# Differential and forgetting attention, product-key experts, then adaptively modulated mixers and FFNs

A Trainium2 kernel in Tile, and a series of changes to it. Each change is traced through the code, then its result is given.

The first stage runs `mixer1` and `peer` per layer on `X`; the second stage runs modulated mixers and feed-forward blocks on `XT`. Most weights arrive by DMA in three `raw` slots, are split by the scalar engine and one elementwise engine into `hi` and `lo`, and are multiplied in three passes on the tensor engine. Tag `A` has four one-bank PSUM slots for the whole kernel, and each phase adds its own PSUM pool. In `peer`, `acc` takes four tiles of tag `A` for the 64 pairs of the main loop. The modulation columns `self.mods` are produced by 36 `ada_block` calls, 18 per layer, popped in order from `ada_todo`; the framework derives slots and semaphore waits from the reads and writes.

## The inputs

The reference program's inputs, by name, type and shape:

~~~text
x: float32 [1, 256, 1024]
norm1_g: float32 [2, 1024]
w_in: float32 [2, 1024, 5128]
b_forget: float32 [2, 8]
diff_lambda: float32 [2, 4, 64]
diff_subln_g: float32 [2, 128]
w_diff_o: float32 [2, 512, 1024]
w_fox_o: float32 [2, 512, 1024]
w_out: float32 [2, 1024, 1024]
norm2_g: float32 [2, 1024]
w_query: float32 [2, 1024, 2048]
sub_keys: float32 [2, 2, 128, 128]
expert_u: float32 [2, 16384, 1024]
expert_v: float32 [2, 16384, 1024]
rel_bias: float32 [32, 4]
final_norm_g: float32 [1024]
c_2: float32 [1, 1024]
ctx_2: float32 [1, 256, 1024]
c_ctx_2: float32 [1024]
ada_w_2: float32 [2, 1024, 9216]
ada_b_2: float32 [2, 9216]
norm_g_2: float32 [2, 3, 1024]
ffn_w_gate_2: float32 [2, 2, 1024, 2816]
ffn_w_up_2: float32 [2, 2, 1024, 2816]
ffn_w_down_2: float32 [2, 2, 2816, 1024]
ab_w_in_2: float32 [1, 1024, 2048]
ab_rpb_2: float32 [1, 8, 15, 31]
ab_w_out_2: float32 [1, 1024, 1024]
mla_w_in_2: float32 [1, 1024, 576]
mla_g_q_2: float32 [1, 384]
mla_g_kv_2: float32 [1, 128]
mla_w_uq_2: float32 [1, 384, 1536]
mla_w_uk_2: float32 [1, 128, 1024]
mla_w_uv_2: float32 [1, 128, 1024]
mla_w_o_2: float32 [1, 1024, 1024]
final_g_2: float32 [1024]
~~~

## The kernel

This version passes the check below. Parts that the changes do not touch are left out, as marked.

~~~python
import math
from contextlib import ExitStack
import concourse.bass as bass
import concourse.tile as tile
from concourse import mybir
F32 = mybir.dt.float32
F32R = mybir.dt.float32r
U32 = mybir.dt.uint32
AF = mybir.ActivationFunctionType
ALU = mybir.AluOpType
AX = mybir.AxisListType
NEG = -1.0e30
EPS = 1e-6
DEPTH = 2
DFF_CH = 22
ADA = dict(gate=5, norm2=0, na=9, ffn=3, mixe=3)
AHEAD, NAT, NAT0 = 17, 15, 10
SMB, SBB, PSM = 4, 4, (2, 1, 1)
MIXSPLIT = lambda nc, i: None
class Emit:
    def __init__(self, tc, ctx, a):
        self.tc, self.nc, self.ctx, self.a = tc, tc.nc, ctx, a
        nc = self.nc
        self.const = ctx.enter_context(tc.tile_pool(name="const", bufs=1))
        self.ring = ctx.enter_context(tc.tile_pool(name="ring", bufs=1))
        self.ps = ctx.enter_context(tc.tile_pool(name="psum", bufs=4, space=bass.MemoryType.PSUM))
        self.small = ctx.enter_context(tc.tile_pool(name="small", bufs=4))
    def sec(self, n):
        pass
    def phase_psum(self, es, name, **bufs):
        self.pp = es.enter_context(self.tc.tile_pool(name="ps_" + name, bufs=1, space=bass.MemoryType.PSUM,
                                                     reuse_waits="tile"))
        self.pbufs = bufs
    def psum(self, shape, tag):
        return self.pp.tile(shape, F32, tag=tag, name=tag, bufs=self.pbufs[tag])
    def psg(self, shape):
        return self.ps.tile(shape, F32, tag="A", name="A")
    def load(self, src, n):
        raw = self.ring.tile([128, 2048], F32, tag="raw", name="raw", bufs=3)
        self.nc.sync.dma_start(raw[:, :n], src)
        return raw
    def split(self, raw, n, eng=None):
        nc = self.nc
        hi = self.ring.tile([128, 2048], F32R, tag="hi", name="hi", bufs=2)
        lo = self.ring.tile([128, 2048], F32R, tag="lo", name="lo", bufs=2)
        for o in range(0, n, 1024):
            c = slice(o, min(n, o + 1024))
            nc.scalar.activation(hi[:, c], raw[:, c], AF.Copy)
            e = eng[o // 1024] if isinstance(eng, tuple) else eng or nc.vector
            e.tensor_tensor(lo[:, c], raw[:, c], hi[:, c].bitcast(F32), op=ALU.subtract)
        return hi, lo
    def weights(self, src, n, eng=None):
        return self.split(self.load(src, n), n, eng)
    def mm3(self, out, l, r, first, last):
        nc = self.nc
        nc.tensor.matmul(out, l[0], r[0], start=first, stop=False)
        nc.tensor.matmul(out, l[0], r[1], start=False, stop=False)
        nc.tensor.matmul(out, l[1], r[0], start=False, stop=last)
    def hilo(self, hi, lo, src):
        self.nc.scalar.activation(hi, src, AF.Copy)
        self.nc.vector.tensor_tensor(lo, src, hi.bitcast(F32), op=ALU.subtract)
    def rstd(self, ss, n, d):
        nc = self.nc
        m = self.small.tile([128, n], F32, tag="rm%d" % n, name="rm")
        nc.vector.tensor_scalar(m, ss, 1.0 / d, EPS, op0=ALU.mult, op1=ALU.add)
        r = self.small.tile([128, n], F32, tag="rr%d" % n, name="rr")
        nc.gpsimd.tensor_tensor(r, m, self.mhalf[:, :n], op=ALU.pow)
        return r
    def gbcast(self, pool, src, n, tag):
        t = pool.tile([128, n], F32, tag=tag, name=tag)
        self.nc.gpsimd.dma_start(t, src.partition_broadcast(128))
        return t
    def constants(self):
        nc, a, c = self.nc, self.a, self.const
        kp = c.tile([128, 364], F32, name="kpack")
# ... lines 76 to 83 left out
        self.iota = c.tile([128, 128], F32, name="iota")
        nc.gpsimd.iota(self.iota, pattern=[[1, 128]], base=0, channel_multiplier=0,
                       allow_small_or_imprecise_dtypes=True)
        self.ones = c.tile([128, 128], F32, name="ones")
        nc.vector.memset(self.ones, 1.0)
        self.mhalf = c.tile([128, 8], F32, name="mhalf")
        nc.vector.memset(self.mhalf, -0.5)
        self.mods = [c.tile([128, 72, 2], F32, name="mods%d" % l) for l in range(DEPTH)]
    def norm_tok(self, pool, X, g, hT, raw=None):
        nc = self.nc
        xg, dg = {}, []
        for tb in range(2):
            ss = []
            for b in range(2):
                c = slice(512 * b, 512 * b + 512)
                junk = pool.tile([128, 512], F32, tag="nsqj", name="nsqj", bufs=2)
                s_ = self.small.tile([128, 1], F32, tag="ss%d" % b, name="ss")
                nc.scalar.activation(junk, X[:, tb, c], AF.Square, accum_out=s_)
                ss.append(s_)
                xg[tb, b] = pool.tile([128, 512], F32, tag="njunk", name="xg", bufs=4)
                nc.vector.tensor_tensor(xg[tb, b], X[:, tb, c], g[:, c], op=ALU.mult)
            m0 = self.small.tile([128, 1], F32, tag="nm0", name="nm0")
            nc.vector.tensor_scalar(m0, ss[0], 1.0 / 1024, EPS, op0=ALU.mult, op1=ALU.add)
            m = self.small.tile([128, 1], F32, tag="nm1", name="nm1")
            nc.vector.tensor_scalar(m, ss[1], 1.0 / 1024, m0, op0=ALU.mult, op1=ALU.add)
            r = self.small.tile([128, 1], F32, tag="nr1", name="nr1")
            nc.gpsimd.tensor_tensor(r, m, self.mhalf[:, :1], op=ALU.pow)
            d = pool.tile([128, 128], F32, tag="ndiag", name="ndiag", bufs=2)
            nc.vector.tensor_scalar(d, self.ident, r, None, op0=ALU.mult)
            dg.append(d)
        for b in range(2):
            for tb in range(2):
                p = self.psg([128, 4, 128])
                for q in range(4):
                    nc.tensor.matmul(p[:, q, :], xg[tb, b][:, 128 * q:128 * q + 128], dg[tb], start=True, stop=True)
# ... lines 119 to 123 left out
    def ada_setup(self):
        nc, a, c = self.nc, self.a, self.const
        self.ada_todo = [(l, nb) for l in range(DEPTH) for nb in range(18)]
        self.sc = c.tile([128, 8, 32], F32, name="adasc")
        nc.vector.memset(self.sc, 0.0)
        nc.scalar.activation(self.sc[:, :, 0:2], self.cv, AF.Silu)
    def ada(self, n):
        for _ in range(min(n, len(self.ada_todo))):
            self.ada_block(*self.ada_todo.pop(0))
    def ada_block(self, l, nb):
        nc, a = self.nc, self.a
        p = self.psg([128, 512])
        for kh in range(2):
            w = self.load(a["ada_w"][l, nb, kh], 2048)
            for cidx in range(4):
                nc.tensor.matmul(p[32 * cidx:32 * cidx + 32, :], self.sc[:, 4 * kh + cidx, :],
                                 w[:, 512 * cidx:512 * cidx + 512], start=kh == 0, stop=kh == 1,
                                 tile_position=(0, 32 * cidx))
        e = self.small.tile([128, 512], F32, tag="adae", name="adae", bufs=2)
        nc.scalar.activation(e, p, AF.Copy)
        p2 = self.psg([128, 4, 2])
        for q in range(4):
            nc.tensor.matmul(p2[:, q, :], e[:, 128 * q:128 * q + 128], self.adasel, start=True, stop=True)
        nc.vector.tensor_tensor(self.mods[l][:, 4 * nb:4 * nb + 4, :], p2,
                                self.adab[:, l, 4 * nb:4 * nb + 4].unsqueeze(2).to_broadcast([128, 4, 2]),
                                op=ALU.add)
    def softmax_rows(self, pool, ps, mask, nk, tag):
        nc = self.nc
        sb = pool.tile([128, 256], F32, tag=tag, name="sb", bufs=SBB)
        mx = pool.tile([128, 1], F32, tag="mx", name="mx", bufs=SMB)
        nc.vector.tensor_tensor_reduce(sb[:, :nk], ps, mask, 1.0, -3.0e38, ALU.add, ALU.max, mx)
        nm = pool.tile([128, 1], F32, tag="nm", name="nm", bufs=SMB)
        nc.vector.tensor_scalar(nm, mx, -1.0, None, op0=ALU.mult)
        s = pool.tile([128, 1], F32, tag="sm", name="sm", bufs=SMB)
        nc.scalar.activation(sb[:, :nk], sb[:, :nk], AF.Exp, bias=nm, accum_out=s)
        r = pool.tile([128, 1], F32, tag="sr", name="sr", bufs=SMB)
        nc.vector.reciprocal(r, s)
        return sb, r
    def mixer1(self, l, X):
        nc, a, tc = self.nc, self.a, self.tc
        lam_init = 0.8 - 0.6 * math.exp(-0.3 * l)
        with ExitStack() as es:
            P = es.enter_context(tc.tile_pool(name="mix%d" % l, bufs=1, reuse_waits="tile"))
            self.phase_psum(es, "mix%d" % l, S=PSM[0], T=PSM[1], Y=PSM[2])
            row = P.tile([128, 1424], F32, name="row")
            (nc.sync if l == 0 else nc.gpsimd).dma_start(row, a["mixrow"][l].partition_broadcast(128))
            g1, lam, subg, bfb = row[:, 0:1024], row[:, 1024:1280], row[:, 1280:1408], row[:, 1408:1424]
            pack = P.tile([128, 2560], F32, name="pack")
            nc.gpsimd.dma_start(pack, a["mixpack"][l])
            biasd = pack[:, 0:1536].rearrange("p (h k) -> p h k", h=4)
            maskf = pack[:, 1536:1920]
            tri = pack[:, 1920:2432].rearrange("p (b k) -> p b k", b=2)
            wffr = pack[:, 2432:2560].rearrange("p (k n) -> p k n", k=8)
            hT = (P.tile([128, 8, 256], F32R, name="hTh"), P.tile([128, 8, 256], F32R, name="hTl"))
            self.sec("m1norm")
            self.norm_tok(P, X, g1, hT)
            lp = P.tile([128, 2, 64], F32, name="lp")
            lv = lam.rearrange("p (a b d) -> p a b d", a=2, b=2)
            nc.vector.tensor_tensor(lp, lv[:, :, 0, :], lv[:, :, 1, :], op=ALU.mult)
            ls2 = P.tile([128, 2], F32, name="ls2")
            nc.vector.tensor_reduce(ls2, lp, axis=AX.X, op=ALU.add)
            nc.scalar.activation(ls2, ls2, AF.Exp)
            nlam = P.tile([128, 1], F32, name="nlam")
# ... lines 187 to 189 left out
            def fm_pair(i):
                w = self.weights(a["w_in_fm"][l, i], 2048, MIXSPLIT(nc, i))
                p = self.psg([128, 2, 256])
                for c in range(2):
                    for k in range(8):
                        o = (c * 8 + k) * 128
                        self.mm3(p[:, c, :], (w[0][:, o:o + 128], w[1][:, o:o + 128]),
                                 (hT[0][:, k, :], hT[1][:, k, :]), k == 0, k == 7)
                return p
            def tm_block(i):
                ps = [self.psg([128, 512]) for _ in range(2)]
                for kh in range(2):
                    w = self.weights(a["w_in_tm"][l, 2 * i + kh], 2048, MIXSPLIT(nc, 4 * i))
                    for tb in range(2):
                        for k4 in range(4):
                            k = 4 * kh + k4
                            ts = slice(128 * tb, 128 * tb + 128)
                            ws = slice(512 * k4, 512 * k4 + 512)
                            self.mm3(ps[tb], (hT[0][:, k, ts], hT[1][:, k, ts]), (w[0][:, ws], w[1][:, ws]),
                                     k == 0, k == 7)
                return ps
            qk = {}
            for nm in ("d", "f"):
                qT = P.tile([128, 4, 256], F32, name="qT" + nm)
                kP = P.tile([128, 4, 2, 256], F32, name="kP" + nm)
                nc.gpsimd.memset(kP[64:128, :, 0, :], 0.0)
                nc.gpsimd.memset(kP[0:64, :, 1, :], 0.0)
                qk[nm] = (qT, kP)
            vtok = {nm: P.tile([128, 2, 512], F32, name="v" + nm) for nm in ("d", "f")}
# ... lines 219 to 233 left out
            wffh = P.tile([128, 8, 16], F32R, name="wffh")
            wffl = P.tile([128, 8, 16], F32R, name="wffl")
# ... lines 236 to 243 left out
            z = P.tile(sh, F32, name="fz")
            nc.vector.tensor_tensor(z, pf, bfb.unsqueeze(1).to_broadcast(sh), op=ALU.add)
            az = P.tile(sh, F32, name="faz")
            nc.vector.scalar_tensor_tensor(az, z, -1.0, z, op0=ALU.mult, op1=ALU.max)
            ez = P.tile(sh, F32, name="fez")
            nc.scalar.activation(ez, az, AF.Exp, scale=-1.0)
            u1 = P.tile(sh, F32, name="fu1")
            nc.vector.tensor_scalar(u1, ez, 1.0, None, op0=ALU.add)
            d1 = P.tile(sh, F32, name="fd1")
            nc.vector.tensor_scalar(d1, u1, -1.0, None, op0=ALU.add)
            nc.vector.tensor_tensor(d1, ez, d1, op=ALU.subtract)
            ru = P.tile(sh, F32, name="fru")
            nc.vector.reciprocal(ru, u1)
            nc.vector.tensor_tensor(d1, d1, ru, op=ALU.mult)
            lu = P.tile(sh, F32, name="flu")
            nc.scalar.activation(lu, u1, AF.Ln)
            nc.vector.tensor_tensor(lu, lu, d1, op=ALU.add)
            lsg = P.tile([128, 2, 128], F32, name="flsg")
# ... lines 262 to 266 left out
            cT = P.tile([128, 256], F32, name="fcT")
            nc.scalar.activation(cT, pc, AF.Copy)
            yf = (P.tile([128, 4, 256], F32R, name="yfh"), P.tile([128, 4, 256], F32R, name="yfl"))
            yd = (P.tile([128, 4, 256], F32R, name="ydh"), P.tile([128, 4, 256], F32R, name="ydl"))
            self.sec("diff")
            qT, kP = qk["d"]
            for tb in range(2):
# ... lines 274 to 276 left out
                for h in range(4):
# ... lines 278 to 284 left out
                    nr = P.tile([128, 1], F32, tag="nr", name="nr", bufs=SMB)
# ... lines 286 to 293 left out
                    wT = P.tile([128, 2, 128], F32, tag="wT", name="wT", bufs=4)
# ... lines 295 to 298 left out
                o = P.tile([128, 4, 128], F32, tag="njunk", name="do", bufs=4)
                nc.scalar.activation(o, po, AF.Copy)
                sq = P.tile([128, 4, 128], F32, tag="njunk", name="dsq", bufs=4)
                nc.vector.tensor_tensor(sq, o, o, op=ALU.mult)
                ss = self.small.tile([128, 4], F32, tag="ss4", name="ss4")
# ... lines 304 to 314 left out
            for tb in range(2):
# ... lines 316 to 319 left out
                for h in range(8):
                    p = self.psum([128, 256], "S")
                    dl = P.tile([128, 128], F32, tag="fdl", name="fdl", bufs=3)
                    nc.vector.tensor_scalar(dl, cT[:, ts], self.fsel[:, 0:1], self.fsel[:, 2 + h:3 + h],
                                            op0=ALU.mult, op1=ALU.add)
                    dr = P.tile([128, 256], F32, tag="fdr", name="fdr", bufs=3)
# ... lines 326 to 334 left out
                    wT = P.tile([128, 2, 128], F32, tag="wT", name="wT", bufs=4)
# ... lines 336 to 342 left out
            gab = P.tile([128, 16, 256], F32, name="gab")
            for i in range(8):
                p = fm_pair(8 + i)
                nc.vector.tensor_copy(gab[:, 2 * i:2 * i + 2, :], p)
                if i >= 8 - ADA["gate"]:
                    self.ada(1)
            for i in range(4):
                nc.scalar.activation(gab[:, 4 * i:4 * i + 4, :], gab[:, 4 * i:4 * i + 4, :], AF.Sigmoid)
            self.sec("do")
            mg = (P.tile([128, 8, 256], F32R, name="hTh"), P.tile([128, 8, 256], F32R, name="hTl"))
            td = P.tile([128, 8, 256], F32, name="kPd")
            for j, (nm, y) in enumerate((("w_do", yd), ("w_fo", yf))):
                for half in range(2):
                    w = self.weights(a[nm][l, half], 2048)
                    for q in range(0, 4, 2):
                        m = 4 * half + q
                        p = self.psg([128, 2, 256])
                        for z in range(2):
                            for k in range(4):
# ... lines 362 to 366 left out
                        else:
                            t = P.tile([128, 2, 256], F32, tag="mt", name="mt", bufs=2)
# ... lines 369 to 372 left out
            for dh in range(2):
                ps = [self.psg([128, 512]) for _ in range(2)]
                for kh in range(2):
                    w = self.weights(a["w_out"][l, 2 * dh + kh], 2048)
                    for tb in range(2):
                        ts = slice(128 * tb, 128 * tb + 128)
                        for k4 in range(4):
                            k = 4 * kh + k4
                            ws = slice(512 * k4, 512 * k4 + 512)
                            self.mm3(ps[tb], (mg[0][:, k, ts], mg[1][:, k, ts]), (w[0][:, ws], w[1][:, ws]),
                                     k == 0, k == 7)
                for tb in range(2):
                    xs = X[:, tb, 512 * dh:512 * dh + 512]
                    nc.vector.tensor_tensor(xs, ps[tb], xs, op=ALU.add)
    def peer(self, l, X, native_pairs, ahead):
        nc, a, tc = self.nc, self.a, self.tc
        with ExitStack() as es:
            P = es.enter_context(tc.tile_pool(name="peer%d" % l, bufs=1, reuse_waits="tile"))
            self.phase_psum(es, "peer%d" % l, S=1, T=1, U=2)
            hT = (P.tile([128, 8, 256], F32R, name="phTh"), P.tile([128, 8, 256], F32R, name="phTl"))
            idxT = P.tile([128, 3, 256], F32, name="idxT")
            def u_pair(pi):
                raw = self.load(a["expert_u"][l, pi], 2048)
                p = self.psum([128, 2, 256], "U")
                nat = pi < native_pairs
                if not nat:
                    w = self.split(raw, 2048)
                for c in range(2):
                    for k in range(8):
                        o = (c * 8 + k) * 128
                        if nat:
                            nc.tensor.matmul(p[:, c, :], raw[:, o:o + 128], hF[:, k, :], start=k == 0, stop=k == 7)
                        else:
                            self.mm3(p[:, c, :], (w[0][:, o:o + 128], w[1][:, o:o + 128]),
                                     (hT[0][:, k, :], hT[1][:, k, :]), k == 0, k == 7)
                act = P.tile([128, 2, 256], F32, tag="act", name="act", bufs=ahead)
                nc.scalar.activation(act, p, AF.Gelu)
                return act
            acts = {}
            hF = P.tile([128, 8, 256], F32, name="phF")
            with ExitStack() as es2:
                Q = es2.enter_context(tc.tile_pool(name="topk%d" % l, bufs=1, reuse_waits="tile"))
                g2 = self.gbcast(Q, a["norm2_g"][l], 1024, "g2")
                skT = Q.tile([128, 2, 128], F32, name="skT")
                nc.gpsimd.dma_start(skT, a["sub_keysT"][l])
                self.sec("norm2")
                self.norm_tok(Q, X, g2, hT)
                self.ada(ADA["norm2"])
                self.sec("query")
                S = [Q.tile([128, 16, 128], F32, name="S%d" % tb) for tb in range(2)]
                for i in range(8):
                    w = self.weights(a["w_query"][l, i], 2048, nc.gpsimd)
                    p = self.psg([128, 2, 256])
                    for c in range(2):
                        for k in range(8):
# ... lines 428 to 430 left out
                    qT = Q.tile([128, 2, 256], F32, tag="qT", name="qT", bufs=2)
                    nc.scalar.activation(qT, p, AF.Copy)
                    p2 = self.psum([128, 2, 2, 128], "S")
                    for tb in range(2):
                        for c in range(2):
                            nc.tensor.matmul(p2[:, tb, c, :], qT[:, c, 128 * tb:128 * tb + 128], skT[:, c, :],
                                             start=True, stop=True)
                    for tb in range(2):
                        nc.scalar.activation(S[tb][:, 2 * i:2 * i + 2, :], p2[:, tb], AF.Copy)
                for b in range(2):
                    ks = slice(4 * b, 4 * b + 4)
                    nc.gpsimd.tensor_tensor(hF[:, ks, :], hT[0][:, ks, :].bitcast(F32), hT[1][:, ks, :].bitcast(F32),
                                            op=ALU.add)
                self.sec("nat0")
                for pi in range(NAT0):
                    acts[pi] = u_pair(pi)
                if l == DEPTH - 1:
                    while self.ada_todo and self.ada_todo[0][0] == 0:
                        self.ada(1)
                self.sec("topk")
                for tb in range(2):
                    V = Q.tile([128, 8, 2, 16], F32, tag="V", name="V", bufs=2)
                    I = Q.tile([128, 8, 2, 16], U32, tag="I", name="I", bufs=2)
                    for hp in range(16):
# ... lines 455 to 458 left out
                        s2 = Q.tile([128, 128], F32, tag="s2", name="s2", bufs=3)
# ... lines 460 to 462 left out
                    If = Q.tile([128, 8, 2, 16], F32, tag="If", name="If", bufs=2)
                    nc.vector.tensor_copy(If, I)
                    C = Q.tile([128, 8, 112], F32, tag="C", name="C", bufs=2)
                    for o, x0, nx, ny in ((0, 0, 4, 16), (64, 4, 12, 4)):
                        sh = [128, 8, nx, ny]
                        nc.vector.tensor_tensor(
                            C[:, :, o:o + nx * ny].rearrange("p h (x y) -> p h x y", x=nx),
                            V[:, :, 0, x0:x0 + nx].unsqueeze(3).to_broadcast(sh),
                            V[:, :, 1, 0:ny].unsqueeze(2).to_broadcast(sh), op=ALU.add)
                    B = Q.tile([128, 8, 16], F32, tag="B", name="B", bufs=2)
                    J = Q.tile([128, 8, 16], U32, tag="J", name="J", bufs=2)
                    for h in range(8):
                        nc.vector.max(B[:, h, 0:8], C[:, h, :])
                        nc.vector.max_index(J[:, h, 0:8], B[:, h, 0:8], C[:, h, :])
                        c2 = Q.tile([128, 112], F32, tag="c2", name="c2", bufs=3)
# ... lines 478 to 480 left out
                    ge = Q.tile([128, 8, 16], F32, tag="ge", name="ge", bufs=2)
                    nc.vector.tensor_tensor(ge, B, B[:, :, 0:1].to_broadcast([128, 8, 16]), op=ALU.subtract)
                    nc.scalar.activation(ge, ge, AF.Exp)
                    gs = self.small.tile([128, 8], F32, tag="gs", name="gs")
# ... lines 485 to 487 left out
                    sel = self.lookup(Q, J, If)
                    pt = self.psum([128, 3, 128], "T")
                    for z, t in enumerate((sel[0], sel[1], ge.rearrange("p h k -> p (h k)"))):
                        nc.tensor.transpose(pt[:, z, :], t, self.ident)
                    nc.scalar.activation(idxT[:, :, 128 * tb:128 * tb + 128], pt, AF.Copy)
            gpool = es.enter_context(tc.tile_pool(name="g%d" % l, bufs=1, reuse_waits="tile"))
            with ExitStack() as es2:
                Q = es2.enter_context(tc.tile_pool(name="gb%d" % l, bufs=1, reuse_waits="tile"))
                G = {}
                for gi in range(2):
                    G[gi] = gpool.tile([128, 32, 32, 8], F32, tag="G", name="G", bufs=2)
                self.sec("gbuild")
                for t0 in range(0, 256, 8):
                    st = Q.tile([128, 2, 32, 8], F32, tag="gst", name="gst", bufs=2)
                    tag = "lo" if (t0 // 8) % 2 else "hi"
                    oh = self.ring.tile([128, 2, 8, 128], F32, tag=tag, name="oh", bufs=2)
                    for hf in range(2):
                        sh = [128, 4, 128]
                        tt = t0 + 4 * hf
                        io = self.iota.unsqueeze(1).to_broadcast(sh)
                        oj, oi = oh[:, 0, 4 * hf:4 * hf + 4, :], oh[:, 1, 4 * hf:4 * hf + 4, :]
                        nc.vector.tensor_tensor(oj, io, idxT[:, 1, tt:tt + 4].unsqueeze(2).to_broadcast(sh),
                                                op=ALU.is_equal)
                        nc.vector.tensor_tensor(oi, io, idxT[:, 0, tt:tt + 4].unsqueeze(2).to_broadcast(sh),
                                                op=ALU.is_equal)
                        ng = 3 if hf else 2
                        sh2 = [128, ng, 128]
                        nc.gpsimd.tensor_tensor(oi[:, 0:ng, :], oi[:, 0:ng, :],
                                                idxT[:, 2, tt:tt + ng].unsqueeze(2).to_broadcast(sh2), op=ALU.mult)
                        for t in range(ng, 4):
                            nc.scalar.activation(oi[:, t, :], oi[:, t, :], AF.Copy, scale=idxT[:, 2, tt + t:tt + t + 1])
                        pg = self.psg([128, 4, 128])
                        for t in range(4):
                            nc.tensor.matmul(pg[:, t, :], oj[:, t, :], oi[:, t, :], start=True, stop=True)
# ... lines 522 to 529 left out
                self.sec("nat1")
                for pi in range(NAT0, native_pairs):
                    acts[pi] = u_pair(pi)
            self.sec("u2")
            for pi in range(native_pairs, min(ahead, 64)):
                acts[pi] = u_pair(pi)
            self.sec("pmain")
            acc = [[self.psg([128, 512]) for _ in range(2)] for _ in range(2)]
            R = es.enter_context(tc.tile_pool(name="pc%d" % l, bufs=2, reuse_waits="tile"))
            for pi in range(64):
                gi, go = divmod(2 * pi, 32)
                if gi >= 2 and go == 0:
                    gt = gpool.tile([128, 32, 32, 8], F32, tag="G", name="G", bufs=2)
                    nc.sync.dma_start(gt, self.gdram[l][gi - 2])
                    G[gi] = gt
                act = acts.pop(pi)
                av = act.rearrange("p c (g t) -> p c g t", t=8)
                nc.vector.tensor_tensor(av, av, G[gi][:, :, go:go + 2, :].rearrange("p g c t -> p c g t"), op=ALU.mult)
                ch = R.tile([128, 2, 256], F32R, tag="ch", name="ch")
                cl = R.tile([128, 2, 256], F32R, tag="cl", name="cl")
                self.hilo(ch, cl, act)
                w = self.weights(a["expert_v"][l, pi], 2048)
                for c in range(2):
                    for tb in range(2):
                        ts = slice(128 * tb, 128 * tb + 128)
                        for dh in range(2):
                            ws = slice(1024 * c + 512 * dh, 1024 * c + 512 * dh + 512)
                            self.mm3(acc[tb][dh], (ch[:, c, ts], cl[:, c, ts]), (w[0][:, ws], w[1][:, ws]),
                                     pi == 0 and c == 0, pi == 63 and c == 1)
                if pi + ahead < 64:
                    acts[pi + ahead] = u_pair(pi + ahead)
            for tb in range(2):
                for dh in range(2):
                    xs = X[:, tb, 512 * dh:512 * dh + 512]
                    nc.vector.tensor_tensor(xs, acc[tb][dh], xs, op=ALU.add)
    def lookup(self, Q, J, If):
        nc = self.nc
        Jv = J.rearrange("p h k -> p (h k)")
        D = Q.tile([128, 4, 128], U32, tag="D", name="D", bufs=2)
# ... lines 569 to 572 left out
        Df = Q.tile([128, 4, 128], F32, tag="Df", name="Df", bufs=2)
        nc.vector.tensor_copy(Df, D)
        nc.vector.tensor_scalar(Df[:, 2, :], Df[:, 2, :], 4.0, None, op0=ALU.add)
        Jf = Q.tile([128, 128], F32, tag="Jf", name="Jf", bufs=2)
        nc.vector.tensor_copy(Jf, Jv)
        nc.vector.tensor_scalar(Jf, Jf, 64.0, None, op0=ALU.is_ge)
        x = Q.tile([128, 2, 128], F32, tag="xy", name="xy", bufs=2)
# ... lines 580 to 582 left out
        sel = []
        sh = [128, 8, 16, 16]
        for z in range(2):
            eq = self.ring.tile(sh, F32, tag=("hi", "lo")[z], name="eq", bufs=2)
            nc.vector.tensor_tensor(eq.rearrange("p h k r -> p (h k) r"),
                                    x[:, z, :].unsqueeze(2).to_broadcast([128, 128, 16]),
                                    self.iota[:, 0:16].unsqueeze(1).to_broadcast([128, 128, 16]), op=ALU.is_equal)
            nc.gpsimd.tensor_tensor(eq, eq, If[:, :, z, :].unsqueeze(2).to_broadcast(sh), op=ALU.mult)
            t = Q.tile([128, 128], F32, tag="sel%d" % z, name="sel", bufs=2)
            nc.vector.tensor_reduce(t, eq.rearrange("p h k r -> p (h k) r"), axis=AX.X, op=ALU.add)
            sel.append(t)
        return sel
    def norm_fm(self, pool, XT, vs, gs, sh, hT):
        nc = self.nc
        for v in vs:
            cs = slice(256 * v, 256 * v + 256)
            for k in range(8):
                sq = self.np_.tile([128, 256], F32, tag="nsq", name="nsq", bufs=4)
# ... lines 601 to 603 left out
                else:
                    nacc = self.np_.tile([128, 256], F32, tag="nsq", name="nacc", bufs=4)
# ... lines 606 to 608 left out
            for k in range(8):
                xr = self.np_.tile([128, 256], F32, tag="nxr", name="nxr", bufs=2)
                nc.vector.tensor_tensor(xr, XT[:, k, cs], rb, op=ALU.mult)
                t = self.np_.tile([128, 256], F32, tag="nt", name="nt", bufs=3)
                nc.scalar.activation(t, xr, AF.Identity, scale=gs[:, k, v:v + 1], bias=sh[:, k, v:v + 1])
                self.hilo(hT[0][:, k, cs], hT[1][:, k, cs], t)
    def rstd_bcast(self, pool, sqs, d):
        nc = self.nc
        pss = self.psum([128, 2, 2], "T")
        n = len(sqs)
        for b in range(2):
# ... lines 620 to 622 left out
        r = self.rstd(pss[:, :, 0], 2, d)
        prb = self.psum([128, 256], "Y")
        for b in range(2):
            dg = self.np_.tile([128, 128], F32, tag="ndg", name="ndg", bufs=2)
# ... lines 627 to 629 left out
    def ffn(self, l, f, XT, hT, n):
        nc, a, tc = self.nc, self.a, self.tc
        with ExitStack() as es:
            P = es.enter_context(tc.tile_pool(name="ffn%d%d" % (l, f), bufs=1, reuse_waits="tile"))
            self.phase_psum(es, "ffn%d%d" % (l, f), D=2, T=1, Y=1)
            vs = (0, 1) if n == 512 else (0,)
            md = self.mods[l]
# ... lines 637 to 642 left out
            for half in range(2):
                ah = P.tile([128, 11, n], F32R, tag="ah", name="ah")
                al = P.tile([128, 11, n], F32R, tag="al", name="al")
                for j in range(11):
# ... lines 647 to 653 left out
                    s = P.tile([128, n], F32, tag="fs", name="fs", bufs=2)
                    nc.scalar.activation(s, pp[0], AF.Silu)
                    t = P.tile([128, n], F32, tag="ft", name="ft", bufs=2)
# ... lines 657 to 665 left out
    def residual(self, XT, m, p, gt, vs):
        for v in vs:
            cs = slice(256 * v, 256 * v + 256)
            self.nc.vector.scalar_tensor_tensor(XT[:, m, cs], p[:, cs], gt[:, m, v:v + 1], XT[:, m, cs],
                                                op0=ALU.mult, op1=ALU.add)
    def mod_cols(self, P, l, i0, gi, gscale):
# ... lines 672 to 674 left out
        gs = self.np_.tile([128, 8, 2], F32, tag="gs", name="gs", bufs=2)
# ... lines 676 to 679 left out
        if gscale != 1.0:
            g2 = self.np_.tile([128, 8, 2], F32, tag="gt", name="gt", bufs=2)
# ... lines 682 to 684 left out
    def fm_chunk(self, p, w, c, K, hT, n, cstride=None):
        for k in range(K):
            o = (c * K + k) * 128
            self.mm3(p, (w[0][:, o:o + 128], w[1][:, o:o + 128]), (hT[0][:, k, :n], hT[1][:, k, :n]),
                     k == 0, k == K - 1)
    def attn_probs(self, P, p, nk, scale, bias=None):
        nc = self.nc
        sb = P.tile([128, 512], F32, tag="pe", name="pe", bufs=3)
        mx = P.tile([128, 1], F32, tag="mx", name="mx", bufs=SMB)
        nm = P.tile([128, 1], F32, tag="nm", name="nm", bufs=SMB)
        s = P.tile([128, 1], F32, tag="sm", name="sm", bufs=SMB)
# ... lines 696 to 699 left out
        else:
            m0 = P.tile([128, 1], F32, tag="m0", name="m0")
# ... lines 702 to 704 left out
            s2 = P.tile([128, 1], F32, tag="sm2", name="sm2")
# ... lines 706 to 708 left out
        r = P.tile([128, 1], F32, tag="sr", name="sr", bufs=SMB)
# ... lines 710 to 712 left out
    def probs_T(self, PT, sb, nkb, qb):
        nc = self.nc
        pt = self.psum([128, 4, 128], "T")
        for kb in range(nkb):
            nc.tensor.transpose(pt[:, kb, :], sb[:, 128 * kb:128 * kb + 128], self.ident)
        nc.scalar.activation(PT[:, :nkb, 128 * qb:128 * qb + 128], pt[:, :nkb, :], AF.Copy)
    def mixer_even(self, l, XT, hT):
        nc, a, tc = self.nc, self.a, self.tc
        with ExitStack() as es:
            P = es.enter_context(tc.tile_pool(name="mixe", bufs=1, reuse_waits="tile"))
# ... lines 723 to 726 left out
            dft = P.tile([128, 1280], F32, name="dft")
# ... lines 728 to 730 left out
            uT = P.tile([128, 4, 512], F32, name="uT")
            qT = P.tile([128, 4, 512], F32, name="nqT")
            kP = P.tile([128, 4, 2, 512], F32, name="nkP")
            nc.gpsimd.memset(kP[64:128, :, 0, :], 0.0)
            nc.gpsimd.memset(kP[0:64, :, 1, :], 0.0)
            v = P.tile([128, 4, 512], F32, name="nv")
# ... lines 737 to 762 left out
            for g in range(4):
                rt = P.tile([128, 4, 256], F32, tag="rt", name="rt", bufs=2)
# ... lines 765 to 777 left out
            for c in range(4):
                bias = P.tile([128, 2, 2, 256], F32, tag="nab", name="nab", bufs=2)
# ... lines 780 to 782 left out
                for hh in range(2):
                    h = 2 * c + hh
                    o = 64 * hh
                    PT = P.tile([128, 4, 256], F32, tag="PT", name="PT", bufs=2)
# ... lines 787 to 794 left out
                    PT = P.tile([128, 4, 256], F32, tag="PT", name="PT", bufs=2)
# ... lines 796 to 813 left out
    def rms_split(self, P, ch, nch, n, g, d, dst):
        nc = self.nc
        for b in range(n // 256):
            cs = slice(256 * b, 256 * b + 256)
            sqs = []
            for k in range(nch):
                sq = self.np_.tile([128, 256], F32, tag="nsq", name="nsq", bufs=4)
# ... lines 821 to 823 left out
            for k in range(nch):
                t = self.np_.tile([128, 256], F32, tag="nt", name="nt", bufs=3)
                nc.vector.scalar_tensor_tensor(t, ch[:, k, cs], g[:, k:k + 1], rb, op0=ALU.mult, op1=ALU.mult)
                self.hilo(dst[0][:, k, cs], dst[1][:, k, cs], t)
    def mixer_odd(self, l, XT, hT):
        nc, a, tc = self.nc, self.a, self.tc
        scale = 192.0 ** -0.5
        with ExitStack() as es:
            P = es.enter_context(tc.tile_pool(name="mixo", bufs=1, reuse_waits="tile"))
# ... lines 833 to 835 left out
            mp = P.tile([128, 644], F32, name="mlapack")
# ... lines 837 to 840 left out
            zq = P.tile([128, 3, 256], F32, name="zq")
            zkv = P.tile([128, 1, 512], F32, name="zkv")
            zr = P.tile([128, 512], F32, name="zr")
# ... lines 844 to 852 left out
            cq = (P.tile([128, 3, 256], F32R, name="cqh"), P.tile([128, 3, 256], F32R, name="cql"))
            ckv = (P.tile([128, 1, 512], F32R, name="ckvh"), P.tile([128, 1, 512], F32R, name="ckvl"))
            self.rms_split(P, zkv, 1, 512, gq[:, 3:4], 128, ckv)
            self.rms_split(P, zq, 3, 256, gq[:, 0:3], 384, cq)
            kr = P.tile([128, 2, 512], F32, name="krP")
            nc.gpsimd.memset(kr[64:128, 0, :], 0.0)
            nc.gpsimd.memset(kr[0:64, 1, :], 0.0)
            def rot(dst, src):
                p = self.psum([128, 256], "S")
                nc.tensor.matmul(p, perm, src, start=True, stop=True)
                t = self.np_.tile([128, 256], F32, tag="nsq", name="rott", bufs=4)
                nc.vector.tensor_tensor(t, p, rope[:, 1, :], op=ALU.mult)
                nc.vector.tensor_tensor(dst, src, rope[:, 0, :], op=ALU.mult)
                nc.vector.tensor_tensor(dst, dst, t, op=ALU.add)
            zl = P.tile([128, 256], F32, name="zl")
# ... lines 868 to 872 left out
            kn = P.tile([128, 8, 512], F32, name="kn")
            v = P.tile([128, 4, 1024], F32, name="mv")
            qn = P.tile([128, 8, 256], F32, name="qn")
            qr = P.tile([128, 4, 256], F32, name="qr")
# ... lines 877 to 889 left out
            for i in range(3):
                w = self.weights(a["mla_uq"][i], 1536)
                for c in range(4):
# ... lines 893 to 897 left out
                    else:
                        t = self.np_.tile([128, 256], F32, tag="nt", name="qrr", bufs=3)
# ... lines 900 to 902 left out
            for h in range(8):
                PT = P.tile([128, 4, 256], F32, tag="PT", name="PT", bufs=2)
# ... lines 905 to 921 left out
    def run(self):
        nc, a, tc, ctx = self.nc, self.a, self.tc, self.ctx
        dpool = ctx.enter_context(tc.tile_pool(name="gdram", bufs=1, space=bass.MemoryType.DRAM))
        self.gdram = [dpool.tile([2, 128, 32, 32, 8], F32, name="gd%d" % l) for l in range(DEPTH)]
        with ExitStack() as es:
            P = es.enter_context(tc.tile_pool(name="x", bufs=1))
            X = P.tile([128, 2, 1024], F32, name="X")
# ... lines 929 to 935 left out
            xt_pool = ctx.enter_context(tc.tile_pool(name="xt", bufs=1, side="right"))
            XT = xt_pool.tile([128, 8, 512], F32, name="XT")
            nc.gpsimd.dma_start(XT[:, :, 256:512], a["ctxT"])
            with ExitStack() as es2:
                N = es2.enter_context(tc.tile_pool(name="fin1", bufs=1, reuse_waits="tile"))
                fg = self.gbcast(N, a["final_norm_g"], 1024, "fg")
                self.norm_tok(N, X, fg, None, XT)
        H = ctx.enter_context(tc.tile_pool(name="h2", bufs=1))
        self.np_ = ctx.enter_context(tc.tile_pool(name="n2", bufs=1))
        def hbuf():
            return (H.tile([128, 8, 512], F32R, tag="h2h", name="h2h"), H.tile([128, 8, 512], F32R, tag="h2l", name="h2l"))
# ... lines 947 to 950 left out
        with ExitStack() as es:
            P = es.enter_context(tc.tile_pool(name="fin2", bufs=1, reuse_waits="tile"))
# ... lines 953 to 955 left out
            for k in range(8):
                sq = self.np_.tile([128, 256], F32, tag="nsq", name="nsq", bufs=4)
# ... lines 958 to 960 left out
                else:
                    nacc = self.np_.tile([128, 256], F32, tag="nsq", name="nacc", bufs=4)
# ... lines 963 to 965 left out
            o = P.tile([128, 8, 256], F32, name="o")
# ... lines 967 to 970 left out
def prep(inp):
    import numpy as np
    f = np.float32
    A = {}
    g = {k: np.asarray(v) for k, v in inp.items()}
    def fm(w):
        K, M = w.shape[0] // 128, w.shape[1] // 128
        t = w.reshape(K, 128, M // 2, 2, 128).transpose(2, 1, 3, 0, 4)
        return np.ascontiguousarray(t).reshape(M // 2, 128, 2 * K * 128)
    def tm(w):
        n = w.shape[1] // 512
        t = w.reshape(2, 4, 128, n, 512).transpose(3, 0, 2, 1, 4)
        return np.ascontiguousarray(t).reshape(2 * n, 128, 2048)
# ... lines 984 to 1091 left out
def fm4(np, w):
    t = w.reshape(4, 128, 2, 4, 128).transpose(2, 1, 3, 0, 4)
    return np.ascontiguousarray(t).reshape(2, 128, 2048)
def kernel(**inputs):
# ... lines 1096 to 1100 left out
    a = {k[3:]: nc.dram_tensor(k, v.shape, mybir.dt.from_np(v.dtype), kind="ExternalInput").ap()
         for k, v in arrays.items()}
    a["out"] = nc.dram_tensor("out", (1024, 256), F32, kind="ExternalOutput").ap()
# ... lines 1104 to 1108 left out
~~~

## The check

Each version is built for the chip and then run in the instruction-level simulator with its race detector on. The run must end, and the outputs must be finite and agree with the reference within bounds. A version can fail by a data race (a PSUM bank conflict among them), a semaphore race, a deadlock, NaN or inf, wrong values, a read of memory that it has not written, or a refusal by the build. The simulator fills memory that was never written with NaN and refuses most reads of bytes that still belong to an earlier tile. Tile gives a tile its slot at its first write; tiles of one tag take their slots in the order in which the code first writes them, while other ready work may be reordered; a deadlock over slots is found when the kernel is built.

## Change 1, to the kernel above

~~~diff
--- before.py
+++ after.py
@@ -13,9 +13,10 @@
 EPS = 1e-6
 DEPTH = 2
 DFF_CH = 22
-ADA = dict(gate=5, norm2=0, na=9, ffn=3, mixe=3)
+ADA = dict(main=6, gate=5, norm2=1, na=9, ffn=3, mixe=3)
 AHEAD, NAT, NAT0 = 17, 15, 10
 SMB, SBB, PSM = 4, 4, (2, 1, 1)
+QSPLIT = lambda nc, i: nc.gpsimd if i >= 2 else None
 MIXSPLIT = lambda nc, i: None
 class Emit:
     def __init__(self, tc, ctx, a):
~~~

The change raises `ADA["norm2"]` from 0 to 1, so `peer` emits one `ada_block` after `norm_tok`, and it adds a `main` entry and a `QSPLIT` lambda that no printed line reads. Two things are to be checked: whether the block's `p` and `p2` obtain slots of tag `A` between `norm_tok` and the query loop, and whether each `self.mods` column is written before its first read.

`self.ada(ADA["norm2"])` stands before `acc` is allocated. The query loop already sends eight `p` tiles through the four slots of tag `A` behind the four tiles of `norm_tok`, so those four return without help from later code. The block adds two requests. Its `p` has one reader, `nc.scalar.activation(e, p, AF.Copy)`, with two `adae` slots for `e`; its `p2` has one reader, the vector add into `self.mods`. Its two loads fit the three `raw` slots. Neither reader needs a tile first written later, so both slots return and the query loop proceeds.

`ada_todo` starts with 18 layer-0 entries. Each layer now pops five in the gate loop and one after `norm_tok`: 12 in all. At `l == DEPTH - 1` the loop `while self.ada_todo and self.ada_todo[0][0] == 0:` pops the other 6. With `norm2=0` the split was 10 and 8. Either way 18 layer-1 entries remain for the second stage. The printed reader, `md = self.mods[l]` in `ffn`, works on `XT`, which is made after `peer`, so the layer-0 columns are written first; the layer-1 blocks are left to the second stage as before.

Verdict: it passes the check.

Result: the version passed the check.

## Change 2, on top of change 1

~~~diff
--- before.py
+++ after.py
@@ -13,7 +13,7 @@
 EPS = 1e-6
 DEPTH = 2
 DFF_CH = 22
-ADA = dict(main=6, gate=5, norm2=1, na=9, ffn=3, mixe=3)
+ADA = dict(main=5, gate=3, norm2=0, na=9, ffn=3, mixe=3)
 AHEAD, NAT, NAT0 = 17, 15, 10
 SMB, SBB, PSM = 4, 4, (2, 1, 1)
 QSPLIT = lambda nc, i: nc.gpsimd if i >= 2 else None
@@ -128,12 +128,12 @@
         self.sc = c.tile([128, 8, 32], F32, name="adasc")
         nc.vector.memset(self.sc, 0.0)
         nc.scalar.activation(self.sc[:, :, 0:2], self.cv, AF.Silu)
-    def ada(self, n):
+    def ada(self, n, ps=None):
         for _ in range(min(n, len(self.ada_todo))):
-            self.ada_block(*self.ada_todo.pop(0))
-    def ada_block(self, l, nb):
+            self.ada_block(*self.ada_todo.pop(0), ps or (self.psg, self.psg))
+    def ada_block(self, l, nb, ps):
         nc, a = self.nc, self.a
-        p = self.psg([128, 512])
+        p = ps[0]([128, 512])
         for kh in range(2):
             w = self.load(a["ada_w"][l, nb, kh], 2048)
             for cidx in range(4):
@@ -422,7 +422,7 @@
                 self.sec("query")
                 S = [Q.tile([128, 16, 128], F32, name="S%d" % tb) for tb in range(2)]
                 for i in range(8):
-                    w = self.weights(a["w_query"][l, i], 2048, nc.gpsimd)
+                    w = self.weights(a["w_query"][l, i], 2048, QSPLIT(nc, i))
                     p = self.psg([128, 2, 256])
                     for c in range(2):
                         for k in range(8):
@@ -557,6 +557,8 @@
                             ws = slice(1024 * c + 512 * dh, 1024 * c + 512 * dh + 512)
                             self.mm3(acc[tb][dh], (ch[:, c, ts], cl[:, c, ts]), (w[0][:, ws], w[1][:, ws]),
                                      pi == 0 and c == 0, pi == 63 and c == 1)
+                if pi % ADA["main"] == ADA["main"] - 1 and l < DEPTH - 1:
+                    self.ada(1, (lambda sh: self.psum(sh, "S"), lambda sh: self.psum(sh, "T")))
                 if pi + ahead < 64:
                     acts[pi + ahead] = u_pair(pi + ahead)
             for tb in range(2):
~~~

The change adds an `ada` call to the main loop of `peer`, with `p` of `ada_block` taken from the passed allocator, lowers the `ADA` counts, and picks the query split engine by `QSPLIT`. Two things are to be checked: whether `p2` can obtain a slot of its tag while `acc` is live, and whether every `self.mods` column is written before its first read under the new counts.

`acc` allocates four tiles of tag `A`, all four slots. They are first written at `pi == 0` and read by the adds into `xs` after pair 63. In these calls of `ada_block`, `p` comes from tag `S`, but `p2 = self.psg([128, 4, 2])` still asks for tag `A`.

The calls fall at `pi` 4, 9, 14 and so on. At 4, `e` fills one `adae` slot and `p2` waits. At 9, the second `adae` slot fills, since `e` is kept for the matmuls into `p2`. At 14, `p` takes the one `S` slot and its copy has no `adae` slot. At 19, `p` has no `S` slot, so its two loads keep two of three `raw` slots. At 24, the first load takes the third and the second waits. The `expert_v` load of pair 25 comes later in tag order, so pair 63 is never reached and `acc` never frees `A`. The circle is closed.

The columns are counted correctly: 3 + 12 + 3 makes the 18 layer-0 blocks. The build stops on the slots.

Verdict: it deadlocks.

Result: the version deadlocked.

~~~text
DeadlockException: Deadlock detected!
Tile A_5268 (needed by I-5269, InstMatmult from kernel.py::147) is waiting for a slot of tag 'A' (without tag= or offset=, a tile's tag is its name) of pool 'psum' (bufs=4); all of that tag's slots are held by A_4825, A_4826, A_4827, A_4828.
Tile adae_6268 (needed by I-6269, InstActivation from kernel.py::144) is waiting for a slot of tag 'adae' (without tag= or offset=, a tile's tag is its name) of pool 'small' (bufs=2); all of that tag's slots are held by adae_5266, adae_5767.
Tile S_6756 (needed by I-6759, InstMatmult from kernel.py::140) is waiting for a slot of tag 'S' (without tag= or offset=, a tile's tag is its name) of pool 'ps_peer0' (bufs=1); all of that tag's slots are held by S_6255.
[cut]
~~~

## Change 3, on top of change 1

~~~diff
--- before.py
+++ after.py
@@ -13,7 +13,7 @@
 EPS = 1e-6
 DEPTH = 2
 DFF_CH = 22
-ADA = dict(main=6, gate=5, norm2=1, na=9, ffn=3, mixe=3)
+ADA = dict(main=5, gate=3, norm2=0, na=9, ffn=3, mixe=3)
 AHEAD, NAT, NAT0 = 17, 15, 10
 SMB, SBB, PSM = 4, 4, (2, 1, 1)
 QSPLIT = lambda nc, i: nc.gpsimd if i >= 2 else None
@@ -128,12 +128,12 @@
         self.sc = c.tile([128, 8, 32], F32, name="adasc")
         nc.vector.memset(self.sc, 0.0)
         nc.scalar.activation(self.sc[:, :, 0:2], self.cv, AF.Silu)
-    def ada(self, n):
+    def ada(self, n, ps=None):
         for _ in range(min(n, len(self.ada_todo))):
-            self.ada_block(*self.ada_todo.pop(0))
-    def ada_block(self, l, nb):
+            self.ada_block(*self.ada_todo.pop(0), ps or (self.psg, self.psg))
+    def ada_block(self, l, nb, ps):
         nc, a = self.nc, self.a
-        p = self.psg([128, 512])
+        p = ps[0]([128, 512])
         for kh in range(2):
             w = self.load(a["ada_w"][l, nb, kh], 2048)
             for cidx in range(4):
@@ -422,7 +422,7 @@
                 self.sec("query")
                 S = [Q.tile([128, 16, 128], F32, name="S%d" % tb) for tb in range(2)]
                 for i in range(8):
-                    w = self.weights(a["w_query"][l, i], 2048, nc.gpsimd)
+                    w = self.weights(a["w_query"][l, i], 2048, QSPLIT(nc, i))
                     p = self.psg([128, 2, 256])
                     for c in range(2):
                         for k in range(8):
@@ -557,6 +557,8 @@
                             ws = slice(1024 * c + 512 * dh, 1024 * c + 512 * dh + 512)
                             self.mm3(acc[tb][dh], (ch[:, c, ts], cl[:, c, ts]), (w[0][:, ws], w[1][:, ws]),
                                      pi == 0 and c == 0, pi == 63 and c == 1)
+                if pi % ADA["main"] == ADA["main"] - 1 and l < DEPTH - 1:
+                    self.ada(1)
                 if pi + ahead < 64:
                     acts[pi + ahead] = u_pair(pi + ahead)
             for tb in range(2):
~~~

The change adds `self.ada(1)` to the main loop of `peer`, gives `ada` an optional allocator pair, lowers the `ADA` counts, and picks the query split engine by `QSPLIT`. Two things are to be checked: whether every `self.mods` column is written before its first read under the new counts, and whether `p` and `p2` can obtain slots of tag `A` while `acc` is live.

For the columns, `i >= 8 - ADA["gate"]` gives three blocks per layer, `norm2=0` gives none, and `pi % 5 == 4` with `l < DEPTH - 1` gives 12 calls in layer 0. That is 3 + 12 + 3 = 18, all layer-0 blocks, before the second stage reads `self.mods`. In code order this place holds.

`acc` allocates four tiles of tag `A`, which has `bufs=4`. They are written from `pi == 0` and read only by the adds into `xs` after pair 63. `self.ada(1)` passes no allocators, so `ps or (self.psg, self.psg)` asks tag `A` for `p` at pair 4, with no slot free.

The two `ada_w` loads of that call land in two of the three `raw` slots and stay, because their matmuls write `p`. Pairs 5 to 9 go on through the third slot. The call at pair 9 puts its first load there, and that matmul stands behind the blocked `p`. Its second load waits, and the `expert_v` load of pair 10 follows it in tag order. Pair 63 never runs, `acc` is never released, and the circle closes: a deadlock.

Verdict: it deadlocks.

Result: the version deadlocked.

~~~text
DeadlockException: Deadlock detected!
Tile G_9572 (needed by I-9573, InstDMACopy from kernel.py::544) is waiting for a slot of tag 'G' (without tag= or offset=, a tile's tag is its name) of pool 'g0' (bufs=2); all of that tag's slots are held by G_3672, G_8030.
Tile A_5253 (needed by I-5256, InstMatmult from kernel.py::140) is waiting for a slot of tag 'A' (without tag= or offset=, a tile's tag is its name) of pool 'psum' (bufs=4); all of that tag's slots are held by A_4825, A_4826, A_4827, A_4828.
Tile raw_5761 (needed by I-5762, InstDMACopy from kernel.py::41) is waiting for a slot of tag 'raw' (without tag= or offset=, a tile's tag is its name) of pool 'ring' (bufs=3); all of that tag's slots are held by raw_5254, raw_5260, raw_5755.
[cut]
~~~

## Change 4, on top of change 1

~~~diff
--- before.py
+++ after.py
@@ -13,7 +13,7 @@
 EPS = 1e-6
 DEPTH = 2
 DFF_CH = 22
-ADA = dict(main=6, gate=5, norm2=1, na=9, ffn=3, mixe=3)
+ADA = dict(main=5, gate=3, norm2=0, na=9, ffn=3, mixe=3)
 AHEAD, NAT, NAT0 = 17, 15, 10
 SMB, SBB, PSM = 4, 4, (2, 1, 1)
 QSPLIT = lambda nc, i: nc.gpsimd if i >= 2 else None
@@ -128,12 +128,12 @@
         self.sc = c.tile([128, 8, 32], F32, name="adasc")
         nc.vector.memset(self.sc, 0.0)
         nc.scalar.activation(self.sc[:, :, 0:2], self.cv, AF.Silu)
-    def ada(self, n):
+    def ada(self, n, ps=None):
         for _ in range(min(n, len(self.ada_todo))):
-            self.ada_block(*self.ada_todo.pop(0))
-    def ada_block(self, l, nb):
+            self.ada_block(*self.ada_todo.pop(0), ps or (self.psg, self.psg))
+    def ada_block(self, l, nb, ps):
         nc, a = self.nc, self.a
-        p = self.psg([128, 512])
+        p = ps[0]([128, 512])
         for kh in range(2):
             w = self.load(a["ada_w"][l, nb, kh], 2048)
             for cidx in range(4):
@@ -142,7 +142,7 @@
                                  tile_position=(0, 32 * cidx))
         e = self.small.tile([128, 512], F32, tag="adae", name="adae", bufs=2)
         nc.scalar.activation(e, p, AF.Copy)
-        p2 = self.psg([128, 4, 2])
+        p2 = ps[1]([128, 4, 2])
         for q in range(4):
             nc.tensor.matmul(p2[:, q, :], e[:, 128 * q:128 * q + 128], self.adasel, start=True, stop=True)
         nc.vector.tensor_tensor(self.mods[l][:, 4 * nb:4 * nb + 4, :], p2,
@@ -422,7 +422,7 @@
                 self.sec("query")
                 S = [Q.tile([128, 16, 128], F32, name="S%d" % tb) for tb in range(2)]
                 for i in range(8):
-                    w = self.weights(a["w_query"][l, i], 2048, nc.gpsimd)
+                    w = self.weights(a["w_query"][l, i], 2048, QSPLIT(nc, i))
                     p = self.psg([128, 2, 256])
                     for c in range(2):
                         for k in range(8):
@@ -557,6 +557,8 @@
                             ws = slice(1024 * c + 512 * dh, 1024 * c + 512 * dh + 512)
                             self.mm3(acc[tb][dh], (ch[:, c, ts], cl[:, c, ts]), (w[0][:, ws], w[1][:, ws]),
                                      pi == 0 and c == 0, pi == 63 and c == 1)
+                if pi % ADA["main"] == ADA["main"] - 1 and l < DEPTH - 1:
+                    self.ada(1, (lambda sh: self.psum(sh, "S"), lambda sh: self.psum(sh, "T")))
                 if pi + ahead < 64:
                     acts[pi + ahead] = u_pair(pi + ahead)
             for tb in range(2):
~~~

The change adds an `ada` call to the main loop of `peer`, with `p` and `p2` taken from tags `S` and `T`, lowers the `ADA` counts, and picks the query split engine by `QSPLIT`. Two things are to be checked: whether `S` and `T` have free slots at each call while `acc` is live, and whether every `self.mods` column is written before its first read.

The `peer` PSUM pool has `S=1, T=1, U=2`. With four slots of tag `A` that is eight banks, the number the Trainium skill's PSUM page gives per partition. `acc` holds all of `A` through the main loop. The last other `S` tile is the query loop's `p2`, copied to `S[tb]`; the last other `T` tile is `pt`, copied to `idxT`. Both copies stand before the main loop. A call puts `p`, 512 fp32 or one bank, in `S` and `p2` in `T`. `e` empties `S`, and the add into `self.mods` empties `T`. For its slots a later call waits only on those two readers, on the matmuls that read `e` and on `raw` slots whose readers come earlier; none waits for a slot that `acc` holds.

The calls come at `pi` 4, 9, up to 59 in layer 0: 12. The gate loop gives 3 in each layer, so 3 + 12 + 3 = 18 layer-0 blocks. The `while` loop at `l == DEPTH - 1` finds none left, and 18 layer-1 entries stay for the second stage, as many as the version it starts from leaves. The printed reader of `self.mods`, in `ffn`, belongs to that stage.

Verdict: it passes the check.

Result: the version passed the check.

## Change 5, on top of change 4

~~~diff
--- before.py
+++ after.py
@@ -13,7 +13,7 @@
 EPS = 1e-6
 DEPTH = 2
 DFF_CH = 22
-ADA = dict(main=5, gate=3, norm2=0, na=9, ffn=3, mixe=3)
+ADA = dict(main=6, gate=5, norm2=1, na=9, ffn=3, mixe=3)
 AHEAD, NAT, NAT0 = 17, 15, 10
 SMB, SBB, PSM = 4, 4, (2, 1, 1)
 QSPLIT = lambda nc, i: nc.gpsimd if i >= 2 else None
~~~

The change sets the `ADA` counts `main` to 6, `gate` to 5 and `norm2` to 1, which moves `ada_block` calls among the main loop, the gate loop and the point after `norm_tok`. Two things are to be checked: whether every `self.mods` column is written before its first read under these counts, and whether the block after `norm_tok` obtains slots of tag `A` for `p` and `p2`.

Layer 0 pops 5 blocks in the gate loop (`i` 3 to 7), 1 after `norm_tok`, and 10 in the main loop at `pi` 5, 11, up to 59. Layer 1 pops 5 and 1, since `l < DEPTH - 1` bars its main loop. That is 22. The first 18 are all of layer 0, so the `while` loop finds nothing, and the last 4 are layer-1 blocks taken early. Their inputs are `self.sc`, `self.adasel`, `self.adab` and `ada_w`, none of which waits on a layer. With the queue four shorter, each later call reaches its blocks no later than in the version it starts from, and `min(n, len(self.ada_todo))` stops an empty pop. `self.mods` lies in `const`, so early columns are kept for their reader.

The block after `norm_tok` passes no allocators, so `p` and `p2` use tag `A`. `acc` is allocated later in `peer`. `p` is freed by the copy to `e`, and `p2` by the add into `self.mods`; neither needs a later tile. The main-loop calls use `S` and `T`, one slot each, emptied by those same two readers.

Verdict: it passes the check.

Result: the version passed the check.

## Change 6, on top of change 4

~~~diff
--- before.py
+++ after.py
@@ -142,7 +142,7 @@
                                  tile_position=(0, 32 * cidx))
         e = self.small.tile([128, 512], F32, tag="adae", name="adae", bufs=2)
         nc.scalar.activation(e, p, AF.Copy)
-        p2 = ps[1]([128, 4, 2])
+        p2 = self.psg([128, 4, 2])
         for q in range(4):
             nc.tensor.matmul(p2[:, q, :], e[:, 128 * q:128 * q + 128], self.adasel, start=True, stop=True)
         nc.vector.tensor_tensor(self.mods[l][:, 4 * nb:4 * nb + 4, :], p2,
@@ -557,8 +557,6 @@
                             ws = slice(1024 * c + 512 * dh, 1024 * c + 512 * dh + 512)
                             self.mm3(acc[tb][dh], (ch[:, c, ts], cl[:, c, ts]), (w[0][:, ws], w[1][:, ws]),
                                      pi == 0 and c == 0, pi == 63 and c == 1)
-                if pi % ADA["main"] == ADA["main"] - 1 and l < DEPTH - 1:
-                    self.ada(1, (lambda sh: self.psum(sh, "S"), lambda sh: self.psum(sh, "T")))
                 if pi + ahead < 64:
                     acts[pi + ahead] = u_pair(pi + ahead)
             for tb in range(2):
~~~

The change removes the `ada` call from the main loop of `peer` and takes `p2` in `ada_block` from `self.psg` again, leaving the `ADA` counts as they are. Two things are to be checked: whether the remaining calls write every `self.mods` column before its first read, and whether `p` and `p2` obtain slots of tag `A` at each remaining call.

With `gate=3` and `norm2=0`, `mixer1` pops three blocks per layer, six in all, and `peer` pops none after `norm_tok`. `ADA["main"]` now has no reader. At `l == DEPTH - 1` the loop `while self.ada_todo and self.ada_todo[0][0] == 0:` pops the remaining 12 of 18 layer-0 blocks. It ends with 18 layer-1 entries in `ada_todo`, the same queue that 3 + 12 + 3 leaves. `mixer1` and `peer` print no read of `self.mods`; `ffn` reads it on `XT`, which is made after `peer`.

Every printed call now takes `p` and `p2` from tag `A`. In the gate loop the `fm_pair` tile is read by `nc.vector.tensor_copy` ahead of the call. The 12 blocks before `self.sec("topk")` make 24 requests through four slots. The query tiles there are read by the copy to `qT`, and `u_pair` uses tag `U`. Each `p` is freed by the copy to `e`, each `p2` by the add into `self.mods`, so slots keep turning. `acc` takes its four only afterwards, and the main loop asks for no other tile of `A`.

Verdict: it passes the check.

Result: the version passed the check.
